# A change to a kernel

A Trainium2 kernel in Tile. Each change is traced through the code before it is run; then its result is given, and at the end why.

## The inputs

From the reference program:

~~~python
D_MODEL = 1024
BATCH = 1
SEQ = 1024
DEPTH = 1
N_META = 16
BLOCK = 128
META_PAD = BLOCK - N_META
RET_HEADS = 4
RET_DK = D_MODEL // 8
RET_DV = D_MODEL // 4
DIFF_HEADS = 8
DIFF_HD = D_MODEL // 16
DIFF_VD = 2 * DIFF_HD
CONV_WIDTH = D_MODEL
CONV_K = 3
N_BRANCH = 3
BRANCH_W = D_MODEL
D_FF = 4 * D_MODEL
EPS = 1e-6
NEG_INF = -1e30
IN_WIDTHS = (RET_HEADS * RET_DK, RET_HEADS * RET_DK, RET_HEADS * RET_DV, RET_HEADS * RET_DV,
             2 * DIFF_HEADS * DIFF_HD, 2 * DIFF_HEADS * DIFF_HD, DIFF_HEADS * DIFF_VD,
             CONV_WIDTH, CONV_WIDTH, CONV_WIDTH, N_BRANCH * D_MODEL)
D_IN = sum(IN_WIDTHS)
kernel_name = "hybrid_retention_diffattn_shortconv_block"
_drawn_inputs = setup_inputs
def setup_inputs(seed: int = 0) -> dict:
    key = jax.random.key(seed)
    ks = jax.random.split(key, 13)
    nrm = jax.random.normal
    f32 = jnp.float32
    return {
        "x": nrm(ks[0], (BATCH, SEQ, D_MODEL), f32),
        "meta_tokens": nrm(ks[1], (N_META, D_MODEL), f32),
        "norm1_w": 1.0 + 0.02 * nrm(ks[2], (DEPTH, D_MODEL), f32),
        "w_in": nrm(ks[3], (DEPTH, D_MODEL, D_IN), f32) * D_MODEL ** -0.5,
        "conv_w": nrm(ks[4], (DEPTH, CONV_K, CONV_WIDTH), f32) * CONV_K ** -0.5,
        "diff_lambda": 0.1 * nrm(ks[5], (DEPTH, 4, DIFF_HD), f32),
        "diff_subln_w": 1.0 + 0.02 * nrm(ks[6], (DEPTH, DIFF_VD), f32),
        "w_branch": nrm(ks[7], (DEPTH, N_BRANCH, BRANCH_W, D_MODEL), f32) * BRANCH_W ** -0.5,
        "w_out": nrm(ks[8], (DEPTH, D_MODEL, D_MODEL), f32) * D_MODEL ** -0.5,
        "norm2_w": 1.0 + 0.02 * nrm(ks[9], (DEPTH, D_MODEL), f32),
        "w_up": nrm(ks[10], (DEPTH, D_MODEL, D_FF), f32) * D_MODEL ** -0.5,
        "w_down": nrm(ks[11], (DEPTH, D_FF, D_MODEL), f32) * D_FF ** -0.5,
        "final_norm_w": 1.0 + 0.02 * nrm(ks[12], (D_MODEL,), f32),
    }
def setup_inputs(seed=0):
    import zlib
    import numpy as np
    out = dict(_drawn_inputs(seed))
    spreads = {}
    factors = {'diff_subln_w': 7.148, 'norm2_w': 3.545, 'final_norm_w': 2.875}
    for name, (base, spread) in spreads.items():
        noise = np.random.default_rng([zlib.crc32(name.encode()), seed]).standard_normal(out[name].shape)
        drawn = base * np.exp(spread * noise) if base else spread * noise
        out[name] = __import__('jax').numpy.asarray(drawn.astype(out[name].dtype))
    for name, factor in factors.items():
        out[name] = (out[name] * factor).astype(out[name].dtype)
    return out
~~~

## The kernel

This version passes the check below. Parts that the changes do not touch are left out, as marked.

~~~python
import math
from contextlib import ExitStack, nullcontext
import numpy as np
import concourse.bacc as bacc
import concourse.bass as bass
import concourse.tile as tile
from concourse import mybir
from concourse._compat import with_exitstack
from concourse.bass_utils import run_bass_kernel_spmd
F32 = mybir.dt.float32
F32R = mybir.dt.float32r
I32 = mybir.dt.int32
AF = mybir.ActivationFunctionType
ALU = mybir.AluOpType
P = 128
D = 1024
SEQ = 1024
META = 16
T = SEQ + META
KT = D // P
FF = 4 * D
EPS = 1e-6
NEG = -1e30
LAM_INIT = 0.8 - 0.6 * math.exp(-0.3 * 0)
RH = 4
DH = 8
G_RQ, G_RK, G_RV, G_RG = 0, 4, 8, 16
G_DQ, G_DK, G_DV = 24, 32, 40
G_CB, G_CC, G_CX, G_GATE = 48, 56, 64, 72
CH_ALL = ((0, 348), (348, 346), (694, 346))
CH_TOK = ((META, 512), (META + 512, 512))
CH_CONV = ((META - 2, 342), (META + 340, 342), (META + 682, 342))
V_N1, V_N2, V_FN, V_CONV, V_SUB = 0, 8, 16, 24, 48
R_GK, R_KD, R_KM, R_S, R_S2 = 0, 4, 8, 12, 16
C_Z, C_ID, C_MASK, C_RT = 0, T, T + P, T + 2 * P
C_W = T + 2 * P + 20
SLOTS = {"H": 16, "A": 6, "Q": 4, "B": 4, "S": 2, "C": 8, "t2": 7, "R": 1}
PSB = {"mm": 3, "s": 2, "t": 2, "o": 1}
TCK = dict(schedule_with_timeline_sim=True)
TURNS = ("mm", "s", "t", "mm", "s", "t", "mm")
LOE = (0, 1)
SQP = (2,)
SQL = 0
VL = 2
HP = 0
LAG = 1
POOLF = ((1, 2, 3, 5, 6, 7), (1, 3, 5, 7), (1, 5))
TAIL = ((0, 512), (512, 256), (768, 256))
ATT_WAITS = (0, 0, 1, 1, 1, 2, 2, 2, 1, 1, 2, 2)
RET_WAITS = (2, 1, 2, 1, 2, 1, 2, 1, 2)
def split_cols(n):
    k = max(1, -(-n // 512))
    out, c = [], 0
    for i in range(k):
        w = -(-(n - c) // (k - i))
        w += w % 2
        w = min(w, n - c)
        out.append((c, w))
        c += w
    return out
@with_exitstack
def trunk_kernel(ctx: ExitStack, tc, x, w_in, w_branch, w_out, w_up, w_down, w_down2, w_down3, vecs, lam_in, consts, y):
    nc = tc.nc
    PSUM = bass.MemoryType.PSUM
    mixers, gates = ExitStack(), ExitStack()
    cp = ctx.enter_context(tc.tile_pool(name="cp", bufs=1, side="left"))
    sm = mixers.enter_context(tc.tile_pool(name="sm", bufs=6, side="left"))
    ap = mixers.enter_context(tc.tile_pool(name="ap", bufs=1, side="left"))
    sp = mixers.enter_context(tc.tile_pool(name="sp", bufs=1, side="left"))
    xp = gates.enter_context(tc.tile_pool(name="xp", bufs=1, side="right"))
    wp = gates.enter_context(tc.tile_pool(name="wp", bufs=3, side="right"))
    ps = gates.enter_context(tc.tile_pool(name="ps", bufs=1, space=PSUM))
    dp = ctx.enter_context(tc.tile_pool(name="dp", bufs=1, space=bass.MemoryType.DRAM))
    uid = [0]
    def slot(tag, shape, dt=F32):
        uid[0] += 1
        return (xp if tag in ("H", "R", "t2") else sp).tile(shape, dt, tag=tag, bufs=SLOTS[tag], name=f"{tag}{uid[0]}")
    def bank(tag):
        uid[0] += 1
        return ps.tile([P, 512], F32, tag=tag, bufs=PSB[tag], name=f"p{tag}{uid[0]}")
    def small(shape, tag, dt=F32, bufs=4):
        uid[0] += 1
        return sm.tile(shape, dt, tag=tag, bufs=bufs, name=f"{tag}{uid[0]}")
    def dram(shape):
        uid[0] += 1
        return dp.tile(shape, F32, tag=f"d{uid[0]}", name=f"d{uid[0]}")
    v = nc.vector
    a = nc.scalar
    def f32(ap):
        return ap.bitcast(F32)
    cst = ap.tile([P, C_W], F32, name="cst")
    vec = cp.tile([P, 49], F32, name="vec")
    onesr = cp.tile([P, P], F32R, name="onesr")
    epst = cp.tile([P, 1], F32, name="epst")
    wsub = cp.tile([P, 1], F32, name="wsub")
    nlam = cp.tile([P, 1], F32, name="nlam")
    ma = [ap.tile([96, 256], F32R, name=f"ma{i}") for i in range(1)]
    vm = [ap.tile([96, P], F32R, name=f"vm{i}") for i in range(2)]
    ident = cst[:, C_ID:C_ID + P]
    mask = cst[:, C_MASK:C_MASK + P]
    zb = cst[:, C_Z:C_Z + T]
    def rt(col, h, n=P):
        return cst[0:n, C_RT + col + h:C_RT + col + h + 1]
    with tc.high_priority():
        a.preload_act_table_set("natural_log_exp_and_others")
    v.memset(epst, EPS)
    ones = f32(onesr)
    v.memset(ones, 1.0)
    for t in ma + vm:
        v.memset(f32(t), 0.0)
    def split(src, hi, lo, eng=None):
        a.copy(out=hi, in_=src)
        (eng or v).tensor_tensor(out=lo, in0=src, in1=f32(hi), op=ALU.subtract)
    HW = D // 2
    def weights(src, tag=None, lo_eng=nc.gpsimd):
        out = []
        with tc.high_priority():
            for z in range(2):
                uid[0] += 1
                raw = wp.tile([P, HW], F32, tag="raw", name=f"raw{uid[0]}")
                nc.sync.dma_start(out=raw, in_=src[:, z * HW:(z + 1) * HW])
                if tag is None:
                    hi = wp.tile([P, HW], F32R, tag="whi", name=f"whi{uid[0]}")
                    lo = wp.tile([P, HW], F32R, tag="wlo", name=f"wlo{uid[0]}")
                else:
                    both = slot(tag, [P, 2, HW], F32R)
                    hi, lo = both[:, 0], both[:, 1]
                split(raw, hi, lo, lo_eng)
                out.append((hi, lo))
        return out
    def kstep(pt, wt, xs, i, c0, w, start, stop):
        hi, lo = wt[i // 4]
        s = slice((i % 4) * P, (i % 4 + 1) * P)
        xh, xl = xs[i]
        nc.tensor.matmul(pt, lhsT=hi[:, s], rhs=xh[:, c0:c0 + w], start=start, stop=False)
        nc.tensor.matmul(pt, lhsT=hi[:, s], rhs=xl[:, c0:c0 + w], start=False, stop=False)
        nc.tensor.matmul(pt, lhsT=lo[:, s], rhs=xh[:, c0:c0 + w], start=False, stop=stop)
    turns = ["mm"]
    spin = [0]
    def next_bank():
        spin[0] += 1
        return bank(turns[spin[0] % len(turns)])
    def gemm(wt, xs, c0, w):
        pt = next_bank()[:, 0:w]
        n = len(xs)
        for i in range(n):
            kstep(pt, wt, xs, i, c0, w, i == 0, i == n - 1)
        return pt
    def gemm2(wt, xs):
        pts = [next_bank() for _ in range(2)]
        n = len(xs)
        for i in range(n):
            for j in range(2):
                kstep(pts[j], wt, xs, i, j * 512, 512, i == 0, i == n - 1)
        return pts
    def rstd_from(ssq, n, r, u):
        a.activation(out=r, in_=ssq, func=AF.Ln, scale=1.0 / n, bias=epst)
        a.activation(out=r, in_=r, func=AF.Exp, scale=-0.5)
        v.scalar_tensor_tensor(out=u, in0=ssq, scalar=n * EPS, in1=r, op0=ALU.add, op1=ALU.mult)
        v.scalar_tensor_tensor(out=u, in0=u, scalar=-0.5 / n, in1=r, op0=ALU.mult, op1=ALU.mult)
        v.scalar_tensor_tensor(out=r, in0=u, scalar=1.5, in1=r, op0=ALU.add, op1=ALU.mult)
        return r
    def split_scaled(src, scale, hi, lo):
        a.activation(out=hi, in_=src, func=AF.Copy, scale=scale)
        v.scalar_tensor_tensor(out=lo, in0=src, scalar=scale, in1=f32(hi), op0=ALU.mult, op1=ALU.subtract)
    xr = [slot("C", [P, T]) for _ in range(KT)]
    def load_x(ks):
        with tc.high_priority():
            for k in ks:
                nc.sync.dma_start(out=xr[k], in_=x[:, k, :])
    H = [(slot("H", [P, T], F32R), slot("H", [P, T], F32R)) for _ in range(KT)]
    R = slot("R", [P, T])
    def first_groups(g0, g1):
        load_x(range(0, 1))
        with tc.high_priority():
            nc.sync.dma_start(out=vec, in_=vecs)
        wts = [weights(w_in[g0], lo_eng=nc.vector if LOE[0] else nc.gpsimd)]
        load_x(range(1, 3))
# ... lines 179 to 181 left out
        def step(j, i):
            for (c0, w), pt in zip(CH_ALL, pts[j]):
                kstep(pt[:, 0:w], wts[j], H, i, c0, w, i == 0, i == KT - 1)
        def squares(k):
            a.activation(out=xr[k], in_=xr[k], func=AF.Square)
            if 0 < k < KT - 1:
                (nc.gpsimd if k in SQP else v).tensor_tensor(out=xr[0], in0=xr[0], in1=xr[k], op=ALU.add)
# ... lines 189 to 195 left out
        for k in range(KT - SQL, KT):
            squares(k)
        for (c0, w), tag in zip(CH_ALL, ("o", "t", "o")):
            c = slice(c0, c0 + w)
            ssq = bank(tag)[:, 0:w]
            v.tensor_tensor(out=xr[0][:, c], in0=xr[0][:, c], in1=xr[KT - 1][:, c], op=ALU.add)
            nc.tensor.matmul(ssq, lhsT=ones, rhs=xr[0][:, c], start=True, stop=True)
            with tc.high_priority() if HP > 1 else nullcontext():
                rstd_from(ssq, D, R[:, c], slot("t2", [P, w]))
        for k in range(KT - VL, KT):
            step(1, k)
        return [[pt[:, 0:w] for (c0, w), pt in zip(CH_ALL, pp)] for pp in pts]
    def scaled(out, pt, c0, w):
        v.tensor_tensor(out=out, in0=pt, in1=R[:, c0:c0 + w], op=ALU.mult)
    def lambdas():
        lamt = slot("t2", [P, 320])
        nc.sync.dma_start(out=lamt[:, 0:256], in_=lam_in)
        lp = lamt[:, 256:320]
        ls = small([P, 4], "ls", bufs=1)
        for i in range(2):
            v.tensor_tensor(out=lp, in0=lamt[:, i * 128:i * 128 + 64], in1=lamt[:, i * 128 + 64:i * 128 + 128], op=ALU.mult)
            v.tensor_reduce(out=ls[:, i:i + 1], in_=lp, axis=mybir.AxisListType.X, op=ALU.add)
        a.activation(out=ls[:, 2:4], in_=ls[:, 0:2], func=AF.Exp)
        v.tensor_tensor(out=nlam, in0=ls[:, 3:4], in1=ls[:, 2:3], op=ALU.subtract)
        v.tensor_scalar(out=nlam, in0=nlam, scalar1=-LAM_INIT, scalar2=None, op0=ALU.add)
        v.tensor_scalar(out=wsub, in0=vec[:, V_SUB:V_SUB + 1], scalar1=1.0 - LAM_INIT, scalar2=None, op0=ALU.mult)
    dT, cT, rT = (dram([P, KT, SEQ]) for _ in range(3))
    def meta_stack(dst, src, first, scale=None):
        n = src.shape[-1]
        hi_rows = (0, 64) if first else (0, 32)
# ... lines 226 to 236 left out
    def transpose_pairs(src, ncol, each):
        for half in range(2):
            tp = bank("t")
            for i in range(4):
                c0 = META + (half * 4 + i) * P
                nc.tensor.transpose(tp[:, i * P:(i + 1) * P], src[:, c0:c0 + P], ident)
            each(half, tp)
# ... lines 244 to 292 left out
    def diff_attn(h, ops):
# ... lines 294 to 297 left out
        def logits(b, m, st):
# ... lines 299 to 323 left out
            return pt
        def combine(p0, p1, st):
            rs = small([P, 2], "rs")
            v.reciprocal(out=rs, in_=st)
            v.tensor_scalar(out=p1, in0=p1, scalar1=rs[:, 1:2], scalar2=nlam, op0=ALU.mult, op1=ALU.mult)
            v.scalar_tensor_tensor(out=p0, in0=p0, scalar=rs[:, 0:1], in1=p1, op0=ALU.mult, op1=ALU.add)
# ... lines 330 to 360 left out
        def subnorm(g):
            oc = o32[:, g * 256:(g + 1) * 256]
            wk = slot("t2", [P, 2, 256])
            sq = slot("t2", [P, 2, 256], F32R)
            a.activation(out=wk[:, 0], in_=oc, func=AF.Square)
            split(wk[:, 0], sq[:, 0], sq[:, 1])
            ssq = bank("t")[:, 0:256]
            nc.tensor.matmul(ssq, lhsT=onesr, rhs=sq[:, 0], start=True, stop=False)
            nc.tensor.matmul(ssq, lhsT=onesr, rhs=sq[:, 1], start=False, stop=True)
            r = rstd_from(ssq, P, wk[:, 0], wk[:, 1])
            v.scalar_tensor_tensor(out=oc, in0=oc, scalar=wsub, in1=r, op0=ALU.mult, op1=ALU.mult)
# ... lines 372 to 443 left out
            def put_v(i, tp):
                split(tp.rearrange("p (c v) -> p c v", v=P), vt[i][0][:, :, z * P:(z + 1) * P], vt[i][1][:, :, z * P:(z + 1) * P])
# ... lines 446 to 474 left out
    def mm3(out, l, r, start, stop):
        nc.tensor.matmul(out, lhsT=l[0], rhs=r[0], start=start, stop=False)
        nc.tensor.matmul(out, lhsT=l[0], rhs=r[1], start=False, stop=False)
        nc.tensor.matmul(out, lhsT=l[1], rhs=r[0], start=False, stop=stop)
    def ret_core(h, ops, yt):
# ... lines 480 to 484 left out
        def put_k(i, tp):
            c = slice(i * 512, i * 512 + 512)
            a.activation(out=kth[:, c], in_=tp, func=AF.Copy, scale=rt(R_KD, h))
            v.scalar_tensor_tensor(out=ktl[:, c], in0=tp, scalar=rt(R_KD, h), in1=f32(kth[:, c]),
                                   op0=ALU.mult, op1=ALU.subtract)
# ... lines 490 to 496 left out
        for half in range(2):
# ... lines 498 to 516 left out
        def turn(c, ysb):
            tp = bank("t")
            for z in range(2):
                for j in range(2):
                    nc.tensor.transpose(tp[:, (2 * z + j) * P:(2 * z + j + 1) * P], ysb[:, j, z * P:(z + 1) * P], ident)
            for z in range(2):
                a.copy(out=yt[z][:, c * P:(c + 2) * P], in_=tp[:, z * 256:z * 256 + 256])
        pend = []
        for c in range(8):
# ... lines 526 to 542 left out
            if c % 2 == 1:
# ... lines 544 to 552 left out
                it = small([P, 2, 1], "it", dt=I32)
                v.tensor_scalar(out=it, in0=av.bitcast(I32), scalar1=1, scalar2=None, op0=ALU.logical_shift_right)
                v.tensor_scalar(out=it, in0=it, scalar1=-1, scalar2=0x5f3759df, op0=ALU.mult, op1=ALU.add)
                rr = it.bitcast(F32)
                tt = small([P, 2, 1], "tt")
                for _ in range(4):
                    v.tensor_tensor(out=tt, in0=rr, in1=rr, op=ALU.mult)
                    v.scalar_tensor_tensor(out=tt, in0=tt, scalar=-0.5, in1=av, op0=ALU.mult, op1=ALU.mult)
                    v.scalar_tensor_tensor(out=rr, in0=tt, scalar=1.5, in1=rr, op0=ALU.add, op1=ALU.mult)
                v.tensor_scalar(out=rr, in0=rr, scalar1=rt(R_S, h), scalar2=None, op0=ALU.mult)
                for j in range(2):
                    v.tensor_scalar(out=ysb[:, j], in0=ysb[:, j], scalar1=mv[:, j, 0:1], scalar2=rr[:, j],
                                    op0=ALU.subtract, op1=ALU.mult)
                pend.append((c - 1, ysb))
            yield RET_WAITS[1 + c]
            if c % 2 == 0 and pend:
                turn(*pend.pop(0))
        turn(*pend.pop(0))
    def chain(*gens):
        for g in gens:
            yield from g
    def weave(core, fill):
        for n in core:
            for _ in range(n):
                next(fill, None)
        for _ in fill:
            pass
    late = []
    box = []
    for _ in diff_dense(0, box):
        pass
    for h in range(DH):
        ops = box.pop(0)
        nxt = diff_dense(h + 1, box) if h + 1 < DH else ret_dense(0, box)
        weave(diff_attn(h, ops), chain(nxt, conv(h)))
    prev = None
    for h in range(RH):
        for t in late:
            t()
        late.clear()
        ops = box.pop(0)
        yt = []
        fill = []
        if prev is not None:
            fill.append(ret_gate(h - 1, prev))
        if h + 1 < RH:
# ... lines 599 to 601 left out
    for _ in ret_gate(RH - 1, prev):
# ... lines 603 to 605 left out
    pa = ctx.enter_context(tc.tile_pool(name="pa", side="left", **reuse))
    mp = ctx.enter_context(tc.tile_pool(name="mp", side="left", **reuse))
    RING = {"raw": 10, "w": 5, "t": 6, "g": 3, "k": 2, "X": 16}
    def half(i):
        return slice(i * 512, (i + 1) * 512)
    def temp(tag, shape, dt=F32):
        uid[0] += 1
        return (mp if tag in ("raw", "w") else mq).tile(shape, dt, tag=tag, bufs=RING[tag], name=f"{tag}{uid[0]}")
    def opnd(first, shape):
        uid[0] += 1
        pool, n = (pa, 8) if first else (pb, 6)
        return pool.tile(shape, F32R, tag="op", bufs=n, name=f"op{uid[0]}")
    ORDER = ("B11", "B21", "T1", "B22", "T2", "T3", "T4")
    PLAIN = {"B11": (0, 0), "B21": (1, 0), "B22": (1, 1)}
    BR = ((2, cT), (1, dT), (0, rT))
    GD = {br: dram([P, KT, SEQ]) for br, _ in BR}
    READY = ORDER[:5]
    TD = {br: {n: dram([P, 2, 4, 512] if n in READY else [P, 4, 512]) for n in ORDER} for br, _ in BR}
    def ready(br, k, n, src):
        w = temp("w", [P, 2, 512], F32R)
        split(src, w[:, 0], w[:, 1])
        nc.gpsimd.dma_start(out=TD[br][n][:, :, k], in_=f32(w))
    def branch_sums(br, k):
        src = dict(BR)[br]
        b = {}
        for z in range(2):
            for j in range(2):
                b[z, j] = temp("raw", [P, 512])
                nc.sync.dma_start(out=b[z, j], in_=src[:, 4 * z + k, half(j)])
        for n, zj in PLAIN.items():
            ready(br, k, n, b[zj])
        t1 = temp("raw", [P, 512])
        v.tensor_tensor(out=t1, in0=b[0, 1], in1=b[0, 0], op=ALU.subtract)
        t3, t2, t4 = b[1, 1], b[0, 0], b[1, 0]
        v.tensor_tensor(out=t3, in0=t3, in1=b[0, 1], op=ALU.subtract)
        v.tensor_tensor(out=t2, in0=t2, in1=t3, op=ALU.add)
        v.tensor_tensor(out=t4, in0=t4, in1=t2, op=ALU.subtract)
        for n, t in (("T3", t3), ("T4", t4)):
            nc.gpsimd.dma_start(out=TD[br][n][:, k], in_=t)
        ready(br, k, "T1", t1)
        ready(br, k, "T2", t2)
    turns[:] = TURNS
    last_sig = None
    SET = {}
    sums_todo = [(br, k) for br, _ in BR for k in range(4)]
    for n, (br, f) in enumerate((br, f) for br, _ in BR for f in range(KT)):
        wt = weights(w_in[G_GATE + br * KT + f], lo_eng=v)
        for c0, w in CH_TOK:
            pt = gemm(wt, H, c0, w)
            gt = slot("t2", [P, 512])
            scaled(gt, pt, c0, w)
            last_sig = a.activation(out=gt, in_=gt, func=AF.Sigmoid)
            nc.gpsimd.dma_start(out=GD[br][:, f, c0 - META:c0 - META + w], in_=gt)
        if n % 2 == 1:
            branch_sums(*sums_todo.pop(0))
        if 10 <= n < 18 and n % 2 == 0:
            name = ORDER[(n - 10) // 2]
            SET[name] = [opnd(True, [P, 4, 512]) for _ in range(2)]
            for z in range(2):
                nc.sync.dma_start(out=f32(SET[name][z]), in_=TD[2][name][:, z])
    gates.close()
    pb = ctx.enter_context(tc.tile_pool(name="pb", side="right", **reuse))
    mq = ctx.enter_context(tc.tile_pool(name="mq", side="right", **reuse))
    p8 = ctx.enter_context(tc.tile_pool(name="p8", space=PSUM, **reuse))
    def acc_bank():
        uid[0] += 1
        return p8.tile([P, 512], F32, tag="b", bufs=8, name=f"pb{uid[0]}")
    LP, LL = 2, 3
    steps = []
    work = {}
    fetch = {}
    soon = {}
    def at(table, s, fn):
        table.setdefault(s, []).append(fn)
    class Quad:
        def __init__(self, srcs, nk, B, use, pre=False):
            self.srcs, self.nk, self.B, self.use, self.pre = srcs, nk, B, use, pre
            self.A = [[None, None] for _ in range(7)]
            self.raw = {}
            self.kept = {}
        def fill(self, i):
            for p in range(2):
                t = temp("raw", [P, 512])[:, 0:self.nk * P]
                nc.sync.dma_start(out=t, in_=self.srcs[p][i])
                self.raw[p, i] = t
        def load(self, i):
            if i < 2:
                self.fill(i)
            if i == 2:
                for z in ((0, 1, 2, 3) if self.pre else (2, 3)):
                    self.fill(z)
        def op(self, i, p, src):
            w = temp("w", [P, 2, 512], F32R)[:, :, 0:self.nk * P]
            split(src, w[:, 0], w[:, 1])
            self.A[i][p] = (w[:, 0], w[:, 1])
        def prep(self, i, half):
            r = self.raw
            comb = lambda d, x0, x1, o: v.tensor_tensor(out=d, in0=x0, in1=x1, op=o)
            for p in range(2) if half == 0 else ():
                if i == 2:
                    s1 = r[p, 4] = temp("raw", [P, 512])[:, 0:self.nk * P]
                    comb(s1, r[p, 2], r[p, 3], ALU.add)
                elif i == 3:
                    comb(r[p, 4], r[p, 4], r[p, 0], ALU.subtract)
                    comb(r[p, 1], r[p, 1], r[p, 4], ALU.subtract)
                elif i == 5:
                    comb(r[p, 0], r[p, 0], r[p, 2], ALU.subtract)
            self.op(i, half, r[half, (0, 1, 4, 1, 4, 0, 3)[i]])
        def pe(self, i, p):
            if i == 0:
                self.kept["ch", p] = acc_bank()
            if i == 1 or i == 2:
                self.kept["pt", p] = acc_bank()
            pt = self.kept["pt" if i in (1, 2, 3) else "ch", p]
            more = i >= 3
            w, b, nk = self.A[i][p], self.B[ORDER[i]], self.nk
            for k in range(nk):
                s = slice(k * P, (k + 1) * P)
                first = k == 0 and not more
                nc.tensor.matmul(pt, lhsT=w[0][:, s], rhs=b[0][:, k], start=first, stop=False, skip_group_check=True)
                nc.tensor.matmul(pt, lhsT=w[0][:, s], rhs=b[1][:, k], start=False, stop=False, skip_group_check=True)
                nc.tensor.matmul(pt, lhsT=w[1][:, s], rhs=b[0][:, k], start=False, stop=k == nk - 1, skip_group_check=True)
        def keep(self, pt):
            t = temp("t", [P, 512])
            a.copy(out=t, in_=pt)
            return t
        def copy(self, i, p):
            K = self.kept
            if i == 2:
                K["p5", p] = self.keep(K["pt", p])
            elif i == 4:
                K["u2", p] = self.keep(K["ch", p])
            elif i == 5:
                self.add(K["ch", p], K["p5", p])
        def add(self, pt, sb):
            v.tensor_tensor(out=sb, in0=pt, in1=sb, op=ALU.add)
        def evac(self, i, p):
            K = self.kept
            if i == 0:
                K["p1", p] = self.keep(K["ch", p])
            elif i == 1:
                self.add(K["pt", p], K["p1", p])
                self.use(p, 0, 0, K["p1", p])
            elif i == 4:
                self.add(K["pt", p], K["u2", p])
                self.use(p, 0, 1, K["u2", p])
            elif i == 5:
                self.use(p, 1, 1, K["p5", p])
            elif i == 6:
                self.use(p, 1, 0, K["ch", p])
    def open_op(B, name, nk, left):
        if nk == 4:
            B[name] = (opnd(left, [P, 4, 512]), opnd(left, [P, 4, 512]))
        else:
            both = opnd(left, [P, 2, 2, 512])
            B[name] = (both[:, 0], both[:, 1])
    G = nc.gpsimd
    def turn_over(L, B, nk, source, in_parts, left_names):
        def load(name, z):
            if z == 0:
                open_op(B, name, nk, name in left_names)
            G.dma_start(out=f32(B[name][z]), in_=source(name)[:, z])
        whole = []
        for i, name in enumerate(ORDER):
            if name in in_parts:
                for z in range(2):
                    at(fetch, L + i + 1 + z, lambda name=name, z=z: load(name, z))
            else:
                at(fetch, L + i + 1, lambda name=name: whole_load(name))
                whole += [(name, k) for k in range(nk)]
        def whole_load(name):
            open_op(B, name, nk, name in left_names)
            G.dma_start(out=f32(B[name][1]), in_=source(name))
        def split_op(name, k):
            oh, ol = B[name]
            split(f32(ol[:, k]), oh[:, k], ol[:, k])
        n0 = 7 - len(whole) // nk
        for n, (name, k) in enumerate(whole):
            at(work, L + n0 + 3 + n // 3 * (1 if nk == 4 else 2), lambda name=name, k=k: split_op(name, k))
    def product_step(q, i):
        steps.append((lambda: q.load(i), lambda p: q.prep(i, p), lambda p: q.pe(i, p), lambda p: q.evac(i, p), lambda p: q.copy(i, p)))
    def pairs_of(w, quad):
        return [[w[2 * p + r][:, half(z)] for r in range(2) for z in range(2)] for p in (2 * quad, 2 * quad + 1)]
    M = {}
    FIRST = ORDER[:4]
    SETS = {2: SET, 1: {}, 0: {}}
    for n, (br, _) in enumerate(BR):
        for quad in range(2):
            L = len(steps)
            gt = {}
            def gate_load(r, j, br=br, quad=quad, gt=gt):
                for p in range(2):
                    gt[p, r, j] = temp("g", [P, 512])
                    nc.sync.dma_start(out=gt[p, r, j], in_=GD[br][:, 4 * quad + 2 * p + r, half(j)])
            def use(p, r, j, src, br=br, quad=quad, gt=gt):
                f = 4 * quad + 2 * p + r
                g = gt[p, r, j]
                if br == 2:
                    M[f, j] = temp("X", [P, 512])
                    v.tensor_tensor(out=M[f, j], in0=src, in1=g, op=ALU.mult)
                else:
                    v.tensor_tensor(out=g, in0=src, in1=g, op=ALU.mult)
                    v.tensor_tensor(out=M[f, j], in0=M[f, j], in1=g, op=ALU.add)
            for s, (r, j) in ((-1, (0, 0)), (2, (0, 1)), (4, (1, 1)), (5, (1, 0))):
                at(fetch, L + s, lambda r=r, j=j, fn=gate_load: fn(r, j))
            q = Quad(pairs_of(w_branch[br * KT:(br + 1) * KT], quad), 4, SETS[br], use)
            for i in range(7):
                product_step(q, i)
        if n < 2:
            nxt = BR[n + 1][0]
            turn_over(L, SETS[nxt], 4, lambda name, nxt=nxt: TD[nxt][name], READY, FIRST)
    def last_load(name):
        open_op(SET, name, 4, False)
        if name in READY:
            for z in range(2):
                G.dma_start(out=f32(SET[name][z]), in_=TD[2][name][:, z])
        else:
            G.dma_start(out=f32(SET[name][1]), in_=TD[2][name])
    def last_split(name):
        oh, ol = SET[name]
        for k in range(4):
            split(f32(ol[:, k]), oh[:, k], ol[:, k])
    for i, name in enumerate(ORDER[4:]):
        at(fetch, i, lambda name=name: last_load(name))
        if name not in READY:
            at(work, 2 + i, lambda name=name: last_split(name))
    MO = {}
    KO = (0, 1, 2, 3, 4, 6, 5, 7)
    def merged(f, js):
        if f not in MO:
            MO[f] = opnd(True, [P, 2, SEQ])
        for j in js:
            split(M[f, j], MO[f][:, 0, half(j)], MO[f][:, 1, half(j)])
    for s, todo in ((3, ((0, (0, 1)), (1, (0, 1)))), (4, ((2, (0, 1)), (3, (0, 1)))), (5, ((4, (0,)), (6, (0,)))),
                    (8, ((4, (1,)), (6, (1,)))), (9, ((5, (1,)), (7, (1,))))):
        for f, js in todo:
            at(work, L + s, lambda f=f, js=js: merged(f, js))
    at(soon, L + 7, lambda: [merged(f, (0,)) for f in (5, 7)])
    S0 = len(steps)
    X2 = {}
    xd = dram([P, KT, SEQ])
    xin, sq, acc, R2 = {}, {}, {}, {}
    class Out:
        def __init__(self, j, f):
            self.j, self.f = j, f
            self.w = []
        def load(self):
            self.raw = [temp("raw", [P, 512]) for _ in range(2)]
            for z in range(2):
                nc.sync.dma_start(out=self.raw[z], in_=w_out[self.f][:, half(z)])
        def load_x(self):
            self.x = temp("g", [P, 512])
            nc.sync.dma_start(out=self.x, in_=x[:, self.f, META + self.j * 512:META + self.j * 512 + 512])
        def prep(self, z):
            w = temp("w", [P, 2, 512], F32R)
            split(self.raw[z], w[:, 0], w[:, 1])
            self.w.append(w)
        def pe(self, p):
            if p == 0:
                self.pt = acc_bank()
            for n in range(4 * p, 4 * p + 4):
                k = KO[n]
                wt, s = self.w[k // 4], slice(k % 4 * P, k % 4 * P + P)
                mh, ml = MO[k][:, 0, half(self.j)], MO[k][:, 1, half(self.j)]
                nc.tensor.matmul(self.pt, lhsT=wt[:, 0, s], rhs=mh, start=n == 0, stop=False)
                nc.tensor.matmul(self.pt, lhsT=wt[:, 0, s], rhs=ml, start=False, stop=False)
                nc.tensor.matmul(self.pt, lhsT=wt[:, 1, s], rhs=mh, start=False, stop=n == 7)
        def evac(self, p):
            if p == 0:
                return
            f, j = self.f, self.j
            xc = X2[f, j] = temp("X", [P, 512])
            v.tensor_tensor(out=xc, in0=self.pt, in1=self.x, op=ALU.add)
            if f == 0:
                acc[j] = temp("k", [P, 512])
                a.activation(out=acc[j], in_=xc, func=AF.Square)
            else:
                sq[j] = temp("t", [P, 512])
                a.activation(out=sq[j], in_=xc, func=AF.Square)
                if f < KT - 1:
                    v.tensor_tensor(out=acc[j], in0=acc[j], in1=sq[j], op=ALU.add)
        def store(self):
            G.dma_start(out=xd[:, self.f, half(self.j)], in_=X2[self.f, self.j])
    for j in range(2):
        for f in range(KT):
            o = Out(j, f)
            s = len(steps)
            at(fetch, s - 2, o.load_x)
            at(fetch, s + 1, o.store)
            steps.append((o.load, o.prep, o.pe, o.evac, lambda p: None))
    def token_scale(j):
        ssq = acc_bank()
        nc.tensor.matmul(ssq, lhsT=ones, rhs=acc[j], start=True, stop=False)
        nc.tensor.matmul(ssq, lhsT=ones, rhs=sq[j], start=False, stop=True)
        R2[j] = rstd_from(ssq, D, temp("k", [P, 512]), temp("t", [P, 512]))
    US = {}
    U_LEFT = ORDER[3:]
    def blk(z, j, k):
        return X2[4 * z + k, j]
    def normalise(z, j, k):
        xc = blk(z, j, k)
        f = 4 * z + k
        v.scalar_tensor_tensor(out=xc, in0=xc, scalar=vec[:, V_N2 + f:V_N2 + f + 1], in1=R2[j], op0=ALU.mult, op1=ALU.mult)
    def up_ops(name, src, ks):
        if name not in US:
            open_op(US, name, 4, name in U_LEFT)
        for k in ks:
            split(blk(*src, k), US[name][0][:, k], US[name][1][:, k])
    def up_plain(name, ks):
        for k in ks:
            normalise(*PLAIN[name], k)
        up_ops(name, PLAIN[name], ks)
    def differ(dst, x0, x1, ks=range(4)):
        for k in ks:
            v.tensor_tensor(out=blk(*dst, k), in0=blk(*x0, k), in1=blk(*x1, k), op=ALU.subtract)
    def up_t1(ks):
        for k in ks:
            normalise(0, 1, k)
        differ((0, 1), (0, 1), (0, 0), ks)
        up_ops("T1", (0, 1), ks)
    E0 = len(steps)
    mid = {S0 + 9: lambda: token_scale(0), E0: lambda: token_scale(1)}
    for n, name in enumerate(ORDER[:2]):
        for z in range(2):
            at(work, S0 + 10 + 2 * n + z, lambda name=name, z=z: up_plain(name, (2 * z, 2 * z + 1)))
    def up_norm(name):
        for k in range(4):
            normalise(*PLAIN[name], k)
    for n, fn in ((1, lambda: up_t1((0, 1))), (2, lambda: up_t1((2, 3))), (3, lambda: up_norm("B22")),
                  (4, lambda: up_ops("B22", (1, 1), range(4))), (5, lambda: differ((1, 1), (1, 1), (0, 1))),
                  (6, lambda: up_ops("T2", (1, 1), range(4))), (6, lambda: differ((0, 0), (1, 1), (0, 0))),
                  (7, lambda: up_ops("T3", (0, 0), range(4))), (7, lambda: differ((1, 0), (1, 0), (1, 1))),
                  (8, lambda: up_ops("T4", (1, 0), range(4)))):
        at(work, E0 + n, fn)
    BLOCKS = ((0, 4), (4, 4), (8, 4), (12, 2))
    U_READY = ("B11", "B21")
    UD = [{name: dram([P, 2, n, 512] if name in U_READY else [P, n, 512]) for name in ORDER} for _, n in BLOCKS]
    UL = [dram([P, SEQ]) for _ in range(4)]
    FIRST_U = ["g", "g", "g", "k"]
    now = [0]
    def up_use(pair):
        U = {}
        def put(dst, src):
            at(fetch, now[0] + 1, lambda: G.dma_start(out=dst, in_=src))
        def store(name, *src):
            for b, (p0, n) in enumerate(BLOCKS):
                if p0 <= pair < p0 + n:
                    if len(src) == 1:
                        put(UD[b][name][:, pair - p0], src[0])
                    else:
                        for z in range(2):
                            put(UD[b][name][:, z, pair - p0], src[z])
        def use(p, r, j, src):
            if pair in (4, 5) and (r, j) == (0, 0):
                u = src
            else:
                u = temp(FIRST_U[pair] if pair < 4 and (r, j) == (0, 0) else "X", [P, 512])
            U[r, j] = u
            a.activation(out=u, in_=src, func=AF.Relu)
            a.activation(out=u, in_=u, func=AF.Square)
            if pair >= 14:
                put(UL[2 * (pair - 14) + r][:, half(j)], u)
                return
            if (r, j) == (1, 1):
                store("B22", u)
            if (r, j) == (1, 0):
                at(work, now[0] + 3 + 3 * p, sums)
        def sums():
            t3, t2, t4 = (temp("X", [P, 512]) for _ in range(3))
            v.tensor_tensor(out=t3, in0=U[1, 1], in1=U[0, 1], op=ALU.subtract)
            v.tensor_tensor(out=t2, in0=t3, in1=U[0, 0], op=ALU.add)
            v.tensor_tensor(out=U[0, 1], in0=U[0, 1], in1=U[0, 0], op=ALU.subtract)
            v.tensor_tensor(out=t4, in0=U[1, 0], in1=t2, op=ALU.subtract)
            for name, t in (("T1", U[0, 1]), ("T3", t3), ("T2", t2), ("T4", t4)):
                store(name, t)
            for name in U_READY:
                u, h = U[PLAIN[name]], temp("X", [P, 512])
                split(u, h.bitcast(F32R), u.bitcast(F32R))
                store(name, h, u)
        return use
    ups = []
    for q in range(8):
        uses = [up_use(p) for p in (2 * q, 2 * q + 1)]
        ups.append(Quad(pairs_of(w_up, q), 4, US, lambda p, r, j, src, uses=uses: uses[p](p, r, j, src), pre=q < 3))
    for q, i in [(q, i) for q in range(3) for i in range(2)] + [(q, i) for q in range(3) for i in range(2, 7)] + \
            [(q, i) for q in range(3, 8) for i in range(7)]:
        product_step(ups[q], i)
    DS = [{} for _ in BLOCKS]
    D0 = len(steps)
    XR = {}
    def load_res(p, r, j):
        XR[2 * p + r, j] = temp("X", [P, 512])
        nc.sync.dma_start(out=XR[2 * p + r, j], in_=xd[:, 2 * p + r, half(j)])
    for quad in range(2):
        for s, (r, j) in ((-2, (0, 0)), (-1, (1, 1)), (0, (0, 1)), (2, (1, 0))):
            for p in range(2):
                at(fetch, D0 + 7 * quad + s, lambda p=2 * quad + p, r=r, j=j: load_res(p, r, j))
    def down_use(p, r, j, src):
        xc = XR[2 * p + r, j]
        v.tensor_tensor(out=xc, in0=src, in1=xc, op=ALU.add)
    for b, (p0, nk) in enumerate(BLOCKS):
        turn_over(len(steps) - 7, DS[b], nk, lambda name, b=b: UD[b][name], U_READY, U_LEFT)
        for quad in range(2):
            srcs = []
            for fp in (2 * quad, 2 * quad + 1):
                w = w_down[4 * b + fp] if nk == 4 else w_down2[fp]
                srcs.append([w[:, (2 * r + z) * nk * P:(2 * r + z + 1) * nk * P] for r in range(2) for z in range(2)])
            q = Quad(srcs, nk, DS[b], lambda p, r, j, src, quad=quad: down_use(2 * quad + p, r, j, src))
            for i in range(7):
                product_step(q, i)
    us, wts = [], []
    def last_u(j):
        both = opnd(True, [P, 2, SEQ])
        G.dma_start(out=f32(both[:, 1]), in_=UL[j])
        us.append((both[:, 0], both[:, 1]))
    def last_u_split(j):
        for i in range(2):
            split(f32(us[j][1][:, half(i)]), us[j][0][:, half(i)], us[j][1][:, half(i)])
    def last_w(fp):
        w = opnd(False, [P, 2, 2, HW])
        pair = []
        for z in range(2):
            raw = temp("raw", [P, HW])
            nc.sync.dma_start(out=raw, in_=w_down3[fp][:, z * HW:(z + 1) * HW])
            split(raw, w[:, z, 0], w[:, z, 1])
            pair.append((w[:, z, 0], w[:, z, 1]))
        wts.append(pair)
    N = len(steps)
    for j in range(4):
        at(fetch, N - 12 + j, lambda j=j: last_u(j))
        at(work, N - 9 + 2 * j, lambda j=j: last_u_split(j))
        at(work, (N - 8 + 2 * j) if j < 3 else N, lambda j=j: last_w(j))
    with tc.issue_after(getattr(last_sig, "ins", last_sig)):
        a.preload_act_table_set("natural_log_exp_and_others")
    with tc.manual_schedule():
        for s in range(-LL, N + 2):
            now[0] = s
            if 0 < s <= N:
                steps[s - 1][4](1)
                steps[s - 1][3](0)
                steps[s - 1][3](1)
            for fn in soon.get(s, ()):
                fn()
            if 0 <= s < N:
                steps[s][2](0)
                if s in mid:
                    mid[s]()
                steps[s][2](1)
            if 0 <= s + LP < N:
                steps[s + LP][1](0)
            if 0 <= s < N:
                steps[s][4](0)
            if 0 <= s + LP < N:
                steps[s + LP][1](1)
            for fn in work.get(s, ()):
                fn()
            if 0 <= s + LL < N:
                steps[s + LL][0]()
            for fn in fetch.get(s, ()):
                fn()
    def last_down(c0, w):
        acc = None
        j, c = c0 // 512, slice(c0 % 512, c0 % 512 + w)
        for f in range(KT):
            pt = acc_bank()[:, 0:w]
            for i in range(4):
                kstep(pt, [wts[f // 2][f % 2]], us, i, c0, w, i == 0, i == 3)
            xc = XR[f, j][:, c]
            v.tensor_tensor(out=xc, in0=pt, in1=xc, op=ALU.add)
            sq = temp("t", [P, w])
            a.activation(out=sq, in_=xc, func=AF.Square)
            if f == 0:
# ... lines 1078 to 1082 left out
        ssq = acc_bank()[:, 0:w]
        nc.tensor.matmul(ssq, lhsT=ones, rhs=acc, start=True, stop=False)
        nc.tensor.matmul(ssq, lhsT=ones, rhs=sq, start=False, stop=True)
        r = rstd_from(ssq, D, temp("t", [P, w]), temp("t", [P, w]))
        n = 2
        for k2 in range(KT // n):
            ot = f32(opnd(False, [P, n, w]))
            for k in range(n):
                eng = nc.gpsimd if (n * k2 + k) % 8 in POOLF[TAIL.index((c0, w))] else v
                eng.tensor_tensor(out=ot[:, k], in0=XR[n * k2 + k, j][:, c], in1=r, op=ALU.mult)
            nc.sync.dma_start(out=y[:, n * k2:n * k2 + n, c0:c0 + w], in_=ot)
            yield
    pieces = [last_down(c0, w) for c0, w in TAIL]
    for _ in range(KT):
        next(pieces[0])
    for done, cur in zip(pieces, pieces[1:]):
        for f in range(KT):
            next(cur)
            if f >= LAG:
                next(done, None)
        for _ in done:
            pass
    for _ in pieces[-1]:
        pass
def shape_consts():
    i = np.arange(P, dtype=np.float64)[:, None]
    j = np.arange(T, dtype=np.float64)[None, :]
    dist = META + 7 * P + i - j
    z = np.where(dist >= 0, -dist, NEG)
    ident = np.eye(P)
    mask = (np.arange(P)[None, :] >= np.arange(P)[:, None]).astype(np.float64)
    cols = np.zeros((P, 20))
    r = np.arange(P, dtype=np.float64)
# ... lines 1116 to 1124 left out
def tile_cols(w):
    k, n = w.shape
    return np.ascontiguousarray(w.reshape(k // P, P, n // P, P).transpose(2, 1, 0, 3)).reshape(n // P, P, k)
def kernel(x, meta_tokens, norm1_w, w_in, conv_w, diff_lambda, diff_subln_w, w_branch, w_out,
# ... lines 1129 to 1137 left out
    wd = w_down[0].reshape(16, 2, P, 4, 2, P)
    blocks = lambda p0, n, m: wd[p0:p0 + n * m].reshape(m, n, 2, P, 4, 2, P).transpose(0, 4, 3, 5, 2, 1, 6).reshape(m * 4, P, 4 * n * P)
    arrays = {
        "xt": xt.reshape(KT, P, T).transpose(1, 0, 2),
# ... lines 1142 to 1154 left out
    aps = [nc.dram_tensor(k, t.shape, F32, kind="ExternalInput").ap() for k, t in arrays.items()]
    out = nc.dram_tensor("y", (P, KT, SEQ), F32, kind="ExternalOutput").ap()
# ... lines 1157 to 1162 left out
~~~

## The check

Each version is built for the chip and then run in the instruction-level simulator with its race detector on. The run must end, and the outputs must be finite and agree with the reference within bounds. A version can fail by a data race, a semaphore race, a deadlock, NaN or inf, wrong values, a read of memory that it has not written, or a refusal by the build. The simulator fills memory that was never written with NaN and refuses most reads of bytes that still belong to an earlier tile. Tile gives a tile its slot at its first write; tiles of one tag take their slots in the order in which the code first writes them, while other ready work may be reordered; a deadlock over slots is found when the kernel is built.

## Change 1, to the kernel above

~~~diff
--- before.py
+++ after.py
@@ -112,13 +112,14 @@
         a.copy(out=hi, in_=src)
         (eng or v).tensor_tensor(out=lo, in0=src, in1=f32(hi), op=ALU.subtract)
     HW = D // 2
+    last_load = [None]
     def weights(src, tag=None, lo_eng=nc.gpsimd):
         out = []
         with tc.high_priority():
             for z in range(2):
                 uid[0] += 1
                 raw = wp.tile([P, HW], F32, tag="raw", name=f"raw{uid[0]}")
-                nc.sync.dma_start(out=raw, in_=src[:, z * HW:(z + 1) * HW])
+                last_load[0] = nc.sync.dma_start(out=raw, in_=src[:, z * HW:(z + 1) * HW])
                 if tag is None:
                     hi = wp.tile([P, HW], F32R, tag="whi", name=f"whi{uid[0]}")
                     lo = wp.tile([P, HW], F32R, tag="wlo", name=f"wlo{uid[0]}")
@@ -656,13 +657,14 @@
             scaled(gt, pt, c0, w)
             last_sig = a.activation(out=gt, in_=gt, func=AF.Sigmoid)
             nc.gpsimd.dma_start(out=GD[br][:, f, c0 - META:c0 - META + w], in_=gt)
-        if n % 2 == 1:
-            branch_sums(*sums_todo.pop(0))
-        if 10 <= n < 18 and n % 2 == 0:
-            name = ORDER[(n - 10) // 2]
-            SET[name] = [opnd(True, [P, 4, 512]) for _ in range(2)]
-            for z in range(2):
-                nc.sync.dma_start(out=f32(SET[name][z]), in_=TD[2][name][:, z])
+        with tc.issue_after(getattr(last_load[0], "ins", last_load[0])):
+            if n % 2 == 1:
+                branch_sums(*sums_todo.pop(0))
+            if 10 <= n < 18 and n % 2 == 0:
+                name = ORDER[(n - 10) // 2]
+                SET[name] = [opnd(True, [P, 4, 512]) for _ in range(2)]
+                for z in range(2):
+                    nc.sync.dma_start(out=f32(SET[name][z]), in_=TD[2][name][:, z])
     gates.close()
     pb = ctx.enter_context(tc.tile_pool(name="pb", side="right", **reuse))
     mq = ctx.enter_context(tc.tile_pool(name="mq", side="right", **reuse))
@@ -779,9 +781,9 @@
         def split_op(name, k):
             oh, ol = B[name]
             split(f32(ol[:, k]), oh[:, k], ol[:, k])
-        n0 = 7 - len(whole) // nk
-        for n, (name, k) in enumerate(whole):
-            at(work, L + n0 + 3 + n // 3 * (1 if nk == 4 else 2), lambda name=name, k=k: split_op(name, k))
+        turns = [5] + [6] * 3 + [7] * 2 + [8] * 2 + [9] * 2 + [10] * 4 + [11] * 6
+        for n, (name, k) in zip(turns[len(turns) - len(whole):], whole):
+            at(work, L + n, lambda name=name, k=k: split_op(name, k))
     def product_step(q, i):
         steps.append((lambda: q.load(i), lambda p: q.prep(i, p), lambda p: q.pe(i, p), lambda p: q.evac(i, p), lambda p: q.copy(i, p)))
     def pairs_of(w, quad):
@@ -939,22 +941,26 @@
         at(work, E0 + n, fn)
     BLOCKS = ((0, 4), (4, 4), (8, 4), (12, 2))
     U_READY = ("B11", "B21")
-    UD = [{name: dram([P, 2, n, 512] if name in U_READY else [P, n, 512]) for name in ORDER} for _, n in BLOCKS]
-    UL = [dram([P, SEQ]) for _ in range(4)]
+    U_PARTS = [U_READY if n == 4 else ORDER for _, n in BLOCKS]
+    UD = [{name: dram([P, 2, n, 512] if name in U_PARTS[b] else [P, n, 512]) for name in ORDER} for b, (_, n) in enumerate(BLOCKS)]
+    UL = [dram([P, 2, SEQ]) for _ in range(4)]
     FIRST_U = ["g", "g", "g", "k"]
     now = [0]
     def up_use(pair):
         U = {}
         def put(dst, src):
             at(fetch, now[0] + 1, lambda: G.dma_start(out=dst, in_=src))
-        def store(name, *src):
-            for b, (p0, n) in enumerate(BLOCKS):
-                if p0 <= pair < p0 + n:
-                    if len(src) == 1:
-                        put(UD[b][name][:, pair - p0], src[0])
-                    else:
-                        for z in range(2):
-                            put(UD[b][name][:, z, pair - p0], src[z])
+        b = min(pair // 4, 3)
+        def in_parts(u, dst):
+            h = temp("X", [P, 512])
+            split(u, h.bitcast(F32R), u.bitcast(F32R))
+            put(dst(0), h)
+            put(dst(1), u)
+        def store(name, u):
+            if name in U_PARTS[b]:
+                in_parts(u, lambda z: UD[b][name][:, z, pair - 4 * b])
+            else:
+                put(UD[b][name][:, pair - 4 * b], u)
         def use(p, r, j, src):
             if pair in (4, 5) and (r, j) == (0, 0):
                 u = src
@@ -964,24 +970,22 @@
             a.activation(out=u, in_=src, func=AF.Relu)
             a.activation(out=u, in_=u, func=AF.Square)
             if pair >= 14:
-                put(UL[2 * (pair - 14) + r][:, half(j)], u)
+                at(work, now[0] + 1, lambda: in_parts(u, lambda z: UL[2 * (pair - 14) + r][:, z, half(j)]))
                 return
-            if (r, j) == (1, 1):
+            if (r, j) == (1, 1) and "B22" not in U_PARTS[b]:
                 store("B22", u)
             if (r, j) == (1, 0):
-                at(work, now[0] + 3 + 3 * p, sums)
+                at(work, now[0] + 3 + (2 if pair >= 12 else 3) * p, sums)
         def sums():
             t3, t2, t4 = (temp("X", [P, 512]) for _ in range(3))
             v.tensor_tensor(out=t3, in0=U[1, 1], in1=U[0, 1], op=ALU.subtract)
             v.tensor_tensor(out=t2, in0=t3, in1=U[0, 0], op=ALU.add)
             v.tensor_tensor(out=U[0, 1], in0=U[0, 1], in1=U[0, 0], op=ALU.subtract)
             v.tensor_tensor(out=t4, in0=U[1, 0], in1=t2, op=ALU.subtract)
-            for name, t in (("T1", U[0, 1]), ("T3", t3), ("T2", t2), ("T4", t4)):
+            for name, t in (("T1", U[0, 1]), ("T3", t3), ("T2", t2), ("T4", t4), ("B11", U[0, 0]), ("B21", U[1, 0])):
                 store(name, t)
-            for name in U_READY:
-                u, h = U[PLAIN[name]], temp("X", [P, 512])
-                split(u, h.bitcast(F32R), u.bitcast(F32R))
-                store(name, h, u)
+            if "B22" in U_PARTS[b]:
+                store("B22", U[1, 1])
         return use
     ups = []
     for q in range(8):
@@ -997,14 +1001,14 @@
         XR[2 * p + r, j] = temp("X", [P, 512])
         nc.sync.dma_start(out=XR[2 * p + r, j], in_=xd[:, 2 * p + r, half(j)])
     for quad in range(2):
-        for s, (r, j) in ((-2, (0, 0)), (-1, (1, 1)), (0, (0, 1)), (2, (1, 0))):
+        for s, (r, j) in ((0, (0, 0)), (2, (0, 1)), (3, (1, 1)), (4, (1, 0))):
             for p in range(2):
                 at(fetch, D0 + 7 * quad + s, lambda p=2 * quad + p, r=r, j=j: load_res(p, r, j))
     def down_use(p, r, j, src):
         xc = XR[2 * p + r, j]
         v.tensor_tensor(out=xc, in0=src, in1=xc, op=ALU.add)
     for b, (p0, nk) in enumerate(BLOCKS):
-        turn_over(len(steps) - 7, DS[b], nk, lambda name, b=b: UD[b][name], U_READY, U_LEFT)
+        turn_over(len(steps) - 7, DS[b], nk, lambda name, b=b: UD[b][name], U_PARTS[b], U_LEFT)
         for quad in range(2):
             srcs = []
             for fp in (2 * quad, 2 * quad + 1):
@@ -1016,11 +1020,8 @@
     us, wts = [], []
     def last_u(j):
         both = opnd(True, [P, 2, SEQ])
-        G.dma_start(out=f32(both[:, 1]), in_=UL[j])
+        G.dma_start(out=f32(both), in_=UL[j])
         us.append((both[:, 0], both[:, 1]))
-    def last_u_split(j):
-        for i in range(2):
-            split(f32(us[j][1][:, half(i)]), us[j][0][:, half(i)], us[j][1][:, half(i)])
     def last_w(fp):
         w = opnd(False, [P, 2, 2, HW])
         pair = []
@@ -1033,7 +1034,6 @@
     N = len(steps)
     for j in range(4):
         at(fetch, N - 12 + j, lambda j=j: last_u(j))
-        at(work, N - 9 + 2 * j, lambda j=j: last_u_split(j))
         at(work, (N - 8 + 2 * j) if j < 3 else N, lambda j=j: last_w(j))
     with tc.issue_after(getattr(last_sig, "ins", last_sig)):
         a.preload_act_table_set("natural_log_exp_and_others")
~~~

### Trace

1. The diff, in order.
 - `last_load = [None]`; `weights` stores its sync DMA there (tag "raw" of `wp`).
 - The gate loop puts `branch_sums` and the `SET` loads under `tc.issue_after(...)`.
 - `turn_over`: split times come from a list `turns`.
 - `U_PARTS`, `UD[3]` (all names `[P, 2, 2, 512]`) and `UL` (`[P, 2, SEQ]`) change shape.
 - `in_parts` splits into an "X" tile `h` and stores both halves; pairs 12 to 15 use it for everything.
 - `sums` of pair 13 moves from +6 to +5.
 - `load_res` moves later (tag "X").
 - `turn_over` gets `U_PARTS[b]`.
 - `last_u` loads both halves; `last_u_split` goes.

2. Does `last_load` collide with the later `def last_load(name)`? Both bind one variable of `trunk_kernel`. The list is indexed in `weights` and in the gate loop, and the `def` runs only after that loop. `last_w` loads its weights itself, and no printed line after the `def` calls `weights`. The lambdas `last_load(name)` run inside the schedule, when the name is the function. The two uses do not overlap.

3. Can the `issue_after` edges close a cycle? They order sync loads of trip n behind trip n's weight load. That load waits for a "raw" slot of `wp`, released by earlier `split`s, which wait for "whi"/"wlo" slots, released by matmuls. None of these waits on `branch_sums(n)`, whose tiles are in `mp`, or on the `SET` loads, whose tiles are in `pa`. For n=1 the edge points to the load of `wt` already traced; for n=23 likewise. The edges only point backwards.

4. `turns` in `turn_over` is local, so `next_bank` keeps the outer list. Length: 1+3+2+2+2+4+6 = 20.
 - `U_READY`, nk=4: `whole` has 5×4 = 20. T1 at L+5,6,6,6; B22 at 7,7,8,8; T2 at 9,9,10,10; T3 at 10,10,11,11; T4 at 11 four times. Loads are at L+3, 4, 5, 6, 7, each before its split. The matmuls that read them are at L+9 to L+13, each after its last split.
 - Branches: `whole` is 8, slice `turns[12:]` gives T3 10,10,11,11 and T4 11; readers at L+12 and L+13.
 - nk=2: `whole` is empty and the slice is empty.
 Slots: in the left pool `ol` of B22, T2, T3, T4 come at L+4 to L+7 and the `oh` at L+7, 9, 10, 11. The previous block's last reads are at steps L+3 to L+6, so eight slots suffice.

5. Shapes for b=3. `in_parts` writes `UD[3][name][:, z, pair - 12]`, indices 0 and 1, [P, 512]. `load` reads `source(name)[:, z]`, [P, 2, 512], into `both[:, z]`. For b<3 the plain names keep `[P, n, 512]`, index `pair - 4*b`. `B22` at (1,1) is stored at once only when plain; for b=3 it is stored at the end of `sums`. All seven names are thus written by pairs 12 and 13.

6. Does an in-place split destroy a value still needed? `t3`, `t2`, `U[0, 1]` and `t4` are all computed before the first `store`. After that each tile is split once: U01, t3, t2, t4, U00, U10, U11. No sum reads a `lo` half.

7. "X" has 16 slots. Take E0 as 0: q6 starts at 42, q7 at 49, D0 = 56. At 52, before `sums(12)`, live are pairs 12 and 13 (8) and q7's (0,0) tiles (2): 10. `sums(12)` adds t3, t2, t4 (13) and seven `h` (20), while the puts come at fetch 53. Program order alone would exceed 16. Is that a deadlock?

8. The base shows how such excess is treated: ring "g" has 3, gate (0,1) tiles (2) are loaded at L+2 and read at L+5, yet (1,1) tiles (2) are loaded at L+4. That makes four in code order, and this version passes. So a first write may wait while other engines advance; only a true cycle kills.

9. Look for that cycle. The fourth `h` (T4) on ScalarE needs one of T1's or T3's tiles released by gpsimd puts of fetch 53. Those puts need the T1 and T3 copies and subtracts, all earlier on ScalarE and VectorE. Ahead of them on the gpsimd queue stand loads of `DS[0]`: B21 z=1 and T1 at 52, B22 at 53. B22 needs the slot of `US["B22"]`, freed by PE step 52, whose weights were prepared at s=50. T1 needs PE step 51. None needs a later ScalarE copy. T1, T3 and T2 puts free six slots; six more `h` are wanted (four here, two of q7's (0,0)), and later puts free more. No cycle.

10. At 54: q7's (0,1) tiles 2, pair 13's 4, then +3 and +7 = 16. At 55 (1,1) adds 2 and waits for puts of fetch 55, behind the T3 load, which needs PE step 53; its weights were prepared at s=51 ahead of `work`. That closes too. Then `in_parts` runs at 55, 56, 57, puts end at 58.

11. `load_res`: fetch at D0+0, +2, +3, +4; readers `down_use` at evac times D0+2, +5, +6, +7. Each key exists first; quad 1 likewise from D0+7. The sixteen XR tiles are complete at D0+11 = 67, after the last put at 58, and nothing printed takes a new "X" tile afterwards.

12. `UL`: pairs 14, 15 write all of r, z and `half(j)` by fetch 58. `last_u` reads at N-12, much later, into `both` of equal shape, all bytes. The removed split's only product was `both[:, 0]` and the rounded `both[:, 1]`, now both from DRAM. Tile orders the DRAM reads behind the writes. The lambda's `u`, `r`, `j` are locals of one `use` call, so binding is safe.

13. Operand slots: block 3 holds four left tiles, `last_u` four more, eight in all; block 2's T4 is last read at step N-15, before N-12.

14. Engine rules: the new `split`s are ScalarE copies and VectorE subtracts in SBUF, equal start partitions; stores are plain F32 DMAs from gpsimd, no cast. Left-out lines of `last_down` read `us` through the printed `kstep`.

15. Weighing: the riskiest access is the "X" `h` written at 52 beyond sixteen; it closes because the puts of T1 and T3 depend on nothing later. No fault remains; a pass is forecast, with slot deadlock as the residual risk.

Verdict before the run: it passes the check (chance of passing: 85 in 100).

### Result

The version passed the check. It also gave the right result on a Trainium2 chip.

## Why change 1 passed

A near version deadlocked:

~~~text
DeadlockException: Deadlock detected!
Tile X3391_19579 (needed by I-19580, InstDMACopy from kernel.py::1002) is waiting for a slot of tag 'X' of pool 'mq' (bufs=16); all of that tag's slots are held by X3282_18975, X3303_19110, X3322_19209, X3366_19458, X3367_19462, X3372_19502, X3373_19504, X3376_19510, X3377_19513, X3380_19552, X3381_19553, X3382_19554, X3383_19559, X3384_19562, X3385_19565, X3386_19568.
If the tiles on a line above must be live at the same time, raise bufs= for their tag or give some of them another tag.
  line 1157, in kernel: with tile.TileContext(nc, **TCK) as tc:
~~~

From that version to this one:

~~~diff
--- before.py
+++ after.py
@@ -942,5 +942,5 @@
     BLOCKS = ((0, 4), (4, 4), (8, 4), (12, 2))
     U_READY = ("B11", "B21")
-    U_PARTS = [U_READY for _, n in BLOCKS]
+    U_PARTS = [U_READY if n == 4 else ORDER for _, n in BLOCKS]
     UD = [{name: dram([P, 2, n, 512] if name in U_PARTS[b] else [P, n, 512]) for name in ORDER} for b, (_, n) in enumerate(BLOCKS)]
     UL = [dram([P, 2, SEQ]) for _ in range(4)]
@@ -976,5 +976,5 @@
                 store("B22", u)
             if (r, j) == (1, 0):
-                at(work, now[0] + 3 + 3 * p, sums)
+                at(work, now[0] + 3 + (2 if pair >= 12 else 3) * p, sums)
         def sums():
             t3, t2, t4 = (temp("X", [P, 512]) for _ in range(3))
@@ -1002,5 +1002,5 @@
         nc.sync.dma_start(out=XR[2 * p + r, j], in_=xd[:, 2 * p + r, half(j)])
     for quad in range(2):
-        for s, (r, j) in ((-2, (0, 0)), (-1, (1, 1)), (0, (0, 1)), (2, (1, 0))):
+        for s, (r, j) in ((0, (0, 0)), (2, (0, 1)), (3, (1, 1)), (4, (1, 0))):
             for p in range(2):
                 at(fetch, D0 + 7 * quad + s, lambda p=2 * quad + p, r=r, j=j: load_res(p, r, j))
@@ -1035,5 +1035,5 @@
     for j in range(4):
         at(fetch, N - 12 + j, lambda j=j: last_u(j))
-        at(work, (N - 16 + j) if j < 3 else N - 1, lambda j=j: last_w(j))
+        at(work, (N - 8 + 2 * j) if j < 3 else N, lambda j=j: last_w(j))
     with tc.issue_after(getattr(last_sig, "ins", last_sig)):
         a.preload_act_table_set("natural_log_exp_and_others")
~~~

The tightest place is ring `X`, `"X": 16`, near the handover to the down product. With E0 = 0, quad 7 starts at 49 and D0 is 56.

The near version's message stops at `load_res`. Its sixteen holders fit pass 55:
- three tiles of pair 13, with `U[1, 1]` already free after `t3`;
- two (0,1) and two (1,1) tiles of quad 7;
- two residual tiles loaded at 54;
- `t3`, `t2`, `t4`;
- four `h`, two from `sums` and two from quad 7.

That makes 3+2+2+2+3+4 = 16. The next (1,1) residual load finds no slot. The puts that would release the `sums` tiles come at `fetch` 56. The message does not print the rest of the loop, so the closing edge is only likely.

In this version `((0, (0, 0)), (2, (0, 1)), (3, (1, 1)), (4, (1, 0)))` starts residual loads at 56. `(2 if pair >= 12 else 3) * p` moves pair 13's `sums` to 54 and its puts to 55. At 56, before that pass's puts, ten tiles are live, and the first two residuals make twelve.

The code still asks for more than sixteen at 52 and 55. That wait involves no residual load, and the build accepted it. The rule on first writes comes from the check text; the blocked tag comes from the message.

The trace in hindsight. The forecast was right. Steps 7, 9 and 10 decided it by counting ring `X`: 20 wanted at 52, 16 reached at 54, 18 with (1,1) at 55. Those counts hold for the tiles they name; the `h` tiles of quad 7, which steps 9 and 10 mention, bring the demand to 22 at 52 and to 20 at 55. One step is wrong in a detail: step 14 says that left-out lines of `last_down` read `us`, but that read is in a printed line, `kstep(pt, [wts[f // 2][f % 2]], us, i, c0, w, i == 0, i == 3)`, and the left-out lines are not shown to read it.

Step 11 gives the new load and read times but no count of residual tiles beside the `h` tiles. That is the count the near version failed: 16 held at 55, two of them residuals. Step 8's argument, that blocked first writes let other engines advance, does not by itself separate the two versions.

The pass settles step 7's question about the wait at 52, and the slot risk left in step 15. Left-out lines of `last_down`, named in step 14, did not decide the result.

To carry over. When loads or extra split tiles are moved within a hand-scheduled loop, count the live tiles of their shared tag pass by pass, including early loads for the next phase, against `bufs` and against the pass in which the releasing stores are issued.
